# A change to a kernel

A Trainium2 kernel in Tile. Each change is traced through the code before it is run; then its result is given, and at the end why.

## The inputs

From the reference program:

~~~python
D_MODEL = 1024
BATCH = 1
SEQ = 1024
DEPTH = 2
GRID_W = 64
CTX_LEN = 256
M_HEADS = 4
M_HEAD_DIM = D_MODEL // 8
M_WIDTH = M_HEADS * M_HEAD_DIM
M_CONV = 5
MLSTM_CHUNK = 64
A_HEADS = 4
A_NOPE = D_MODEL // 8
A_ROPE = D_MODEL // 16
A_V = D_MODEL // 8
A_WIDTH = A_HEADS * A_V
Q_LORA = 3 * D_MODEL // 8
KV_LORA = D_MODEL // 4
A_SCALE = (A_NOPE + A_ROPE) ** -0.5
ROPE_BASE = 10000.0
Q_BLOCK = 128
MIX_WIDTH = M_WIDTH + A_WIDTH
OFF_Q = 0
OFF_K = M_WIDTH
OFF_V = 2 * M_WIDTH
OFF_O = 3 * M_WIDTH
OFF_G = 4 * M_WIDTH
OFF_CQ = OFF_G + 4 * M_HEADS
OFF_CKV = OFF_CQ + Q_LORA
OFF_KR = OFF_CKV + KV_LORA
IN_COLS = OFF_KR + A_ROPE
N_EXPERTS = 16
EXPERT_FF = D_MODEL
EC_CAPACITY = 2
ALPHA = (2 * DEPTH) ** 0.25
BETA = (8 * DEPTH) ** -0.25
kernel_name = 'hybrid_mlstm_mla_ecmoe_dit'
_drawn_inputs = setup_inputs
def setup_inputs(seed: int = 0) -> dict:
    key = jax.random.key(seed)
    ks = jax.random.split(key, 24)
    f32 = jnp.float32
    L = DEPTH
    def nrm(k, shape, scale):
        return jax.random.normal(k, shape, f32) * scale
    gate_base = jnp.concatenate([jnp.zeros((M_HEADS,), f32), jnp.linspace(3.0, 6.0, M_HEADS, dtype=f32),
                                 jnp.zeros((M_HEADS,), f32), jnp.linspace(3.0, 6.0, M_HEADS, dtype=f32)])
    return {
        'x': nrm(ks[0], (BATCH, SEQ, D_MODEL), 1.0),
        'c': nrm(ks[1], (BATCH, D_MODEL), 1.0),
        'ctx': nrm(ks[2], (BATCH, CTX_LEN, D_MODEL), 1.0),
        'c_ctx': nrm(ks[3], (D_MODEL,), 1.0),
        'w_mod': nrm(ks[4], (L, D_MODEL, 6 * D_MODEL), 0.5 * D_MODEL ** -0.5),
        'b_mod': nrm(ks[5], (L, 6 * D_MODEL), 0.02),
        'w_in': nrm(ks[6], (L, D_MODEL, IN_COLS), D_MODEL ** -0.5),
        'b_gates': gate_base + nrm(ks[7], (L, 4 * M_HEADS), 0.1),
        'conv_w': nrm(ks[8], (L, M_CONV, 2 * M_WIDTH), M_CONV ** -0.5),
        'conv_b': nrm(ks[9], (L, 2 * M_WIDTH), 0.02),
        'm_norm_w': 1.0 + nrm(ks[10], (L, M_WIDTH), 0.1),
        'q_norm_w': 1.0 + nrm(ks[11], (L, Q_LORA), 0.1),
        'kv_norm_w': 1.0 + nrm(ks[12], (L, KV_LORA), 0.1),
        'w_uq': nrm(ks[13], (L, Q_LORA, A_HEADS * (A_NOPE + A_ROPE)), Q_LORA ** -0.5),
        'w_ukv': nrm(ks[14], (L, KV_LORA, A_HEADS * (A_NOPE + A_V)), KV_LORA ** -0.5),
        'w_out': nrm(ks[15], (L, MIX_WIDTH, D_MODEL), BETA * MIX_WIDTH ** -0.5),
        'ln1_g': 1.0 + nrm(ks[16], (L, D_MODEL), 0.1),
        'ln1_b': nrm(ks[17], (L, D_MODEL), 0.02),
        'w_router': nrm(ks[18], (L, D_MODEL, N_EXPERTS), D_MODEL ** -0.5),
        'w_gate': nrm(ks[19], (L, N_EXPERTS, D_MODEL, EXPERT_FF), D_MODEL ** -0.5),
        'w_up': nrm(ks[20], (L, N_EXPERTS, D_MODEL, EXPERT_FF), D_MODEL ** -0.5),
        'w_down': nrm(ks[21], (L, N_EXPERTS, EXPERT_FF, D_MODEL), BETA * EXPERT_FF ** -0.5),
        'ln2_g': 1.0 + nrm(ks[22], (L, D_MODEL), 0.1),
        'ln2_b': nrm(ks[23], (L, D_MODEL), 0.02),
    }
def setup_inputs(seed=0):
    import zlib
    import numpy as np
    out = dict(_drawn_inputs(seed))
    spreads = {}
    factors = {'ctx': 8.0,
     'c_ctx': 5.126,
     'b_mod': 7.525,
     'conv_w': 3.256,
     'conv_b': 8.0,
     'm_norm_w': 8.0,
     'q_norm_w': 8.0,
     'kv_norm_w': 8.0,
     'w_uq': 6.996}
    for name, (base, spread) in spreads.items():
        noise = np.random.default_rng([zlib.crc32(name.encode()), seed]).standard_normal(out[name].shape)
        drawn = base * np.exp(spread * noise) if base else spread * noise
        out[name] = __import__('jax').numpy.asarray(drawn.astype(out[name].dtype))
    for name, factor in factors.items():
        out[name] = (out[name] * factor).astype(out[name].dtype)
    return out
~~~

## The kernel

This version passes the check below. Parts that the changes do not touch are left out, as marked.

~~~python
import math
from contextlib import ExitStack
import numpy as np
import concourse.bass as bass
import concourse.tile as tile
from concourse import mybir
F32 = mybir.dt.float32
F32R = mybir.dt.float32r
BF = mybir.dt.bfloat16
I32 = mybir.dt.int32
AF = mybir.ActivationFunctionType
OP = mybir.AluOpType
AX = mybir.AxisListType
PSUM = bass.MemoryType.PSUM
D = 1024
T = 1024
TC = 256
TT = T + TC
DEPTH = 2
H = 4
NCH = TT // 128
NXC = T // 128
NE = 16
ALPHA = (2 * DEPTH) ** 0.25
A_SCALE = 192.0 ** -0.5
LN_S = math.log(128.0 ** -0.5)
OFF_Q, OFF_K, OFF_V, OFF_O, OFF_G = 0, 512, 1024, 1536, 2048
OFF_CQ, OFF_CKV, OFF_KR, IN_COLS = 2064, 2448, 2704, 2768
GROUPS = [(0, 512), (512, 512), (1024, 256)]
def rope_tables():
    half = 32
# ... lines 32 to 41 left out
class Kern:
    def __init__(self, tc, A, out):
        self.tc, self.nc, self.A, self.out = tc, tc.nc, A, out
        self.es = ExitStack()
        nc = self.nc
        def dram(name, shape, dt=F32):
            return nc.dram_tensor(name, shape, dt, kind="Internal").ap()
        self.dram = dram
        self.modd = [dram(f"modd{l}", [2, 6 * D]) for l in range(DEPTH)]
# ... lines 51 to 57 stand in the diff
        self.zd = [dram(f"zd{l}", [T, D]) for l in range(DEPTH)]
        self.zcd = dram("zcd", [TC, D])
        self.xn2d = [dram(f"xn2d{l}", [T, D]) for l in range(DEPTH)]
        self.xn2cd = dram("xn2cd", [TC, D])
    def pool(self, es, name, bufs=1, space=None, side=None):
        kw = {"reuse_waits": "tile"}
        if space is not None:
            kw["space"] = space
        if side is not None:
            kw["side"] = side
        return es.enter_context(self.tc.tile_pool(name=name, bufs=bufs, **kw))
    def mm3(self, ps, lh, ll, rh, rl, start, stop):
        mm = self.nc.tensor.matmul
        mm(ps, lh, rh, start=start, stop=False)
        mm(ps, lh, rl, start=False, stop=False)
        mm(ps, ll, rh, start=False, stop=stop)
    def hi_act(self, hi, src):
        self.nc.scalar.activation(hi, src, AF.Copy)
    def lo_dve(self, lo, src, hi):
        self.nc.vector.tensor_tensor(lo, src, hi.bitcast(F32), op=OP.subtract)
    def psum_pool(self):
        pool = self.pool(self.es, "psum", space=PSUM)
        bufs = {"A": 4, "B": 2, "C": 1, "D": 1}
        class P:
            def tile(s, shape, dt, name, tag):
                return pool.tile(shape, dt, name=tag + "_ps", tag=tag, bufs=bufs[tag])
        self.psum = P()
    def consts(self):
        nc = self.nc
        cp = self.pool(self.es, "consts")
        self.cp = cp
        jp = cp.tile([128, 128], F32, name="jp")
        nc.gpsimd.iota(jp, pattern=[[1, 128]], base=0, channel_multiplier=-1, allow_small_or_imprecise_dtypes=True)
        self.ident = cp.tile([128, 128], F32, name="ident")
        nc.vector.tensor_scalar(self.ident, jp, 0.0, None, op0=OP.is_equal)
# ... lines 93 to 96 left out
        self.ones = cp.tile([128, 128], F32, name="ones")
        nc.vector.memset(self.ones, 1.0)
        self.mhalf = cp.tile([128, 16], F32, name="mhalf")
# ... lines 100 to 118 left out
        self.modc = [cp.tile([128, 2, 6, 8], F32, name=f"modc{l}") for l in range(DEPTH)]
        self.ccr = cp.tile([128, 8, 32], F32, name="ccr")
    def rstd(self, out, var, eps, pool):
        nc = self.nc
        n = out.shape[-1]
        t = pool.tile([128, 16], F32, name="rs_t", tag="rs_t", bufs=4)
        nc.vector.tensor_scalar(t[:, :n], var, eps, None, op0=OP.add)
        nc.gpsimd.tensor_tensor(out, t[:, :n], self.mhalf[:, :n], op=OP.pow)
    def ln_stats(self, x, pool):
        nc = self.nc
        st = pool.tile([128, 2, 6], F32, name="ln_st", tag="ln_st", bufs=4)
        mv = pool.tile([128, 2], F32, name="ln_mv", tag="ln_mv", bufs=4)
        for i in range(2):
# ... lines 132 to 147 stand in the diff
        rs = pool.tile([128, 1], F32, name="ln_rs", tag="ln_rs", bufs=4)
        self.rstd(rs, mv[:, 1:2], eps, pool)
        nc.vector.tensor_scalar(out, x, mv[:, 0:1], rs, op0=OP.subtract, op1=OP.mult)
    def layer_norm_act(self, out, x, eps, pool):
        nc = self.nc
# ... lines 153 to 159 stand in the diff
        with ExitStack() as es:
            p = self.pool(es, "siluc")
            cc = p.tile([16, 128], F32, name="cc")
# ... lines 163 to 166 left out
            pt = self.psum.tile([128, 512], F32, name="pt", tag="B")
            nc.tensor.transpose(pt[:, :16], cs, self.ident[:16, :16])
            for s in range(2):
                nc.vector.tensor_copy(self.ccr[:, :, 16 * s:16 * s + 16],
# ... lines 171 to 208 stand in the diff
    def fill(self, n):
        for _ in range(n):
            next(self.filler, None)
    def mod_round(self, *a):
        for _ in self.mod_round_gen(*a):
# ... lines 214 to 220 stand in the diff
                self.layer_norm_rows(xt, xt, 1e-6, p)
                return xt
            xo = p.tile([128, 1024], F32, name="xo", tag="xo", bufs=6)
# ... lines 224 to 233 stand in the diff
                if g:
                    self.fill(self.nfill[0])
            if g == 0:
                ready()
            s = 1 if g == 2 else 0
            for kb in range(8):
# ... lines 240 to 245 stand in the diff
                self.hi_act(hh[:, kb, :], hf[:, :n])
                self.lo_dve(hl[:, kb, :], hf[:, :n], hh[:, kb, :])
            done(g)
    def w_block(self, wp, n=1024):
        hi = wp.tile([128, 8, 128], F32R, name="whi", tag="whi", bufs=2)
        lo = wp.tile([128, 8, 128], F32R, name="wlo", tag="wlo", bufs=2)
        return hi, lo
    def split_w(self, wp, raw):
        hi, lo = self.w_block(wp)
        f = "p a b -> p (a b)"
        self.hi_act(hi.rearrange(f), raw.rearrange(f))
        self.lo_dve(lo.rearrange(f), raw.rearrange(f), hi.rearrange(f))
        return hi, lo
    def load_w_in(self, l, col, wp):
# ... lines 260 to 273 stand in the diff
                     kb == 0, kb == 7)
        return ps
    def layer_cols(self, l, p, psum, tag):
        nc, A = self.nc, self.A
# ... lines 278 to 284 left out
        pt = psum.tile([128, 512], F32, name="pt", tag=tag)
        nc.tensor.transpose(pt[:, :64], rows, self.ident[:64, :64])
        cols = self.cp.tile([128, 64], F32, name=f"cols{l}")
        nc.vector.tensor_copy(cols, pt[:, :64])
        nc.vector.tensor_scalar(cols[:, 0:48], cols[:, 0:48], 0.5, None, op0=OP.mult)
        self.cols = cols
    def gates_weights(self, l, wp, pk):
        nc, A = self.nc, self.A
        wg = wp.tile([128, 8, 128], F32, name="wraw", tag="wraw", bufs=3)[:, :, :16]
        nc.sync.dma_start(wg, A["w_in"][l, :, OFF_G:OFF_G + 16].rearrange("(k p) c -> p k c", p=128))
        raw = wp.tile([128, 8, 128], F32, name="wraw", tag="wraw", bufs=3)
        nc.vector.memset(raw[:, :, 0:64], 0.0)
        nc.sync.dma_start(raw[:, :, 64:128], A["w_in"][l, :, OFF_KR:OFF_KR + 64].rearrange("(k p) c -> p k c", p=128))
        for dst, src in ((0, 0), (4, 8), (32, 4), (36, 12)):
            nc.vector.tensor_copy(raw[:, :, dst:dst + 4], wg[:, :, src:src + 4])
        bc = pk.tile([128, 1], F32, name="bgc")
        nc.vector.memset(bc, 0.0)
        for dst, src in ((0, 0), (4, 8), (32, 4), (36, 12)):
            nc.sync.dma_start(bc[dst:dst + 4, :], A["b_gates"][l, src:src + 4].unsqueeze(1))
        return self.split_w(wp, raw), bc
# ... lines 305 to 313 stand in the diff
        nc.sync.dma_start(sw[96:128, :], GT[64:96, 0:T])
        rc = p.tile([128, 2, T], F32, name="krc")
        nc.sync.dma_start(rc[kp, 0, :], A["rope_c"][kp, :])
        nc.sync.dma_start(rc[kp, 1, :], A["rope_s"][kp, :])
        kr = GT
# ... lines 319 to 337 left out
        def sm(name, shape=(128, 2, 40)):
# ... lines 339 to 342 left out
        nc.scalar.activation(ex, ab, AF.Exp, scale=-1.0)
        nc.scalar.activation(lg, ex, AF.Ln, bias=1.0)
# ... lines 345 to 349 left out
        B, BL = sm("g_B"), sm("g_BL")
# ... lines 351 to 401 left out
        pm = psum.tile([128, 512], F32, name="gp", tag=tag2)
# ... lines 403 to 410 left out
    def conv_silu(self, w, groups, bi, out, p, psum, tag):
        nc = self.nc
        praw = self.pt.tile([128, 1288], F32, name="praw", tag="praw", bufs=1)
        for a in (0, 1026, 1284):
            nc.gpsimd.memset(praw[:, a:a + 2], 0.0)
        if 2 not in groups:
# ... lines 417 to 425 stand in the diff
        nc.vector.tensor_scalar(y[:, :n], praw[:, 0:n], tap(0), self.cols[:, 40 + bi:41 + bi], op0=OP.mult, op1=OP.add)
        for j in range(1, 5):
            nc.vector.scalar_tensor_tensor(y[:, :n], praw[:, j:j + n], tap(j), y[:, :n], op0=OP.mult, op1=OP.add)
        th = praw
        nc.scalar.activation(th[:, :n], y[:, :n], AF.Tanh)
        nc.vector.scalar_tensor_tensor(out[:, 0:1024], th[:, 0:1024], 1.0, y[:, 0:1024], op0=OP.add, op1=OP.mult)
# ... lines 432 to 434 left out
    def mlstm_head(self, l, h, wp, p, psum, ctx_out):
        nc = self.nc
        AFC = AF.Copy
        qg = (0, 1, 2) if ctx_out else (0, 1)
        kT = self.pt.tile([128, TT], F32, name="kT", tag="kT", bufs=2)
        vT = self.pt.tile([128, TT], F32, name="vT", tag="vT", bufs=1)
# ... lines 441 to 454 stand in the diff
        Cf = p.tile([128, NCH, 129], F32, name="Cf", tag="Cf", bufs=1)
        Cb = p.tile([128, NCH, 129], F32, name="Cb", tag="Cb", bufs=1)
        for c in (8, 9, 0, 1, 2, 3, 4, 5, 6, 7):
            cs = slice(c * 128, (c + 1) * 128)
            tp = psum.tile([128, 512], F32, name="tp", tag="B")
            nc.tensor.transpose(tp[:, 0:128], kT[:, cs], self.ident)
            nc.tensor.transpose(tp[:, 128:256], vT[:, cs], self.ident)
# ... lines 462 to 482 left out
        for c0, nq in ((0, 4), (4, 4), (8, 2)):
# ... lines 484 to 532 left out
            for i in range(nq):
                hc = hb[:, c0 + i, :]
                nc.vector.tensor_scalar(hc, hc, mv[:, i, 0:1], rs[:, i:i + 1], op0=OP.subtract, op1=OP.mult)
                nc.tensor.transpose(ht[:, i * 128:(i + 1) * 128], hc, self.ident)
            mo = p.tile([128, 512], F32, name="mo", tag="mo", bufs=1)
            nc.vector.scalar_tensor_tensor(mo[:, :n], ht[:, :n], self.cols[:, 48 + h:49 + h], oT[:, t0:t0 + n],
                                           op0=OP.mult, op1=OP.mult)
# ... lines 540 to 593 stand in the diff
            self.hi_act(outh[:, :, t0:t0 + n], x[:, :nb, :n])
            self.lo_dve(outl[:, :, t0:t0 + n], x[:, :nb, :n], outh[:, :, t0:t0 + n])
    def softmax_tile(self, qh, ql, ST, HI, KRh, KRl, knh, knl, es_, h, i, keys, pa, psum):
        nc = self.nc
        nk = len(keys)
        qs = slice(i * 128, (i + 1) * 128)
# ... lines 600 to 603 left out
            s_ = psum.tile([128, 512], F32, name="ss", tag="A")
# ... lines 605 to 633 left out
        nc, A = self.nc, self.A
# ... lines 635 to 638 left out
        for kb in range(2):
# ... lines 640 to 649 left out
    def phase_mla(self, l, ctx_out, el):
        nc, A = self.nc, self.A
        AFC = AF.Copy
        psum = self.psum
        with ExitStack() as es:
# ... lines 655 to 685 left out
                    ps = psum.tile([128, 512], F32, name="pk", tag="A")
# ... lines 687 to 694 left out
                ps = psum.tile([128, 512], F32, name="pk", tag="A")
# ... lines 696 to 709 left out
            def prep_rope(g, j):
# ... lines 711 to 734 left out
                ST = []
# ... lines 736 to 754 left out
            def weights(g, h, i0, q):
                HI, ST = rope[g, h // 2]
# ... lines 757 to 761 left out
                pv = psum.tile([128, 512], F32, name="pv", tag="D")
                hs = slice(h * 128, (h + 1) * 128)
                for k2 in range(0, len(kbs), 2):
                    pt = psum.tile([128, 512], F32, name="pt", tag="B")
# ... lines 766 to 796 left out
            for n, (g, h, i0) in enumerate(pairs):
# ... lines 798 to 803 left out
                t0, nn = GROUPS[g]
                if i0 + 2 == nn // 128:
                    nc.scalar.dma_start(self.mixd[l][512 + h * 128:512 + (h + 1) * 128, t0:t0 + nn], ao[:, :nn])
    def row(self, p, name, src, n=D, parts=128):
        t = p.tile([parts, n], F32, name=name)
        self.nc.sync.dma_start(t, src.to_broadcast([parts, n]))
        return t
    def shift_scale(self, out, pt, l, s, kb):
        for k in range(4):
            self.nc.scalar.activation(out[:, k, :], pt[:, k * 128:(k + 1) * 128], AF.Identity,
# ... lines 814 to 823 stand in the diff
        AFC = AF.Copy
        tp = self.pool(es_keep, f"tk{l}")
        self.tkp = tp
# ... lines 827 to 834 left out
        self.ring = self.pool(es_keep, f"ring{l}", side="right")
        psum = self.psum
        self.sel = {}
        with ExitStack() as es:
            p = self.pool(es, f"om{l}")
            n_tiles = NCH if ctx_out else NXC
            mixes = {}
            def load_mix(i):
                if i >= n_tiles:
                    return
                mixes[i] = mx = p.tile([128, 8, 128], F32, name="omx", tag="omx", bufs=2)
# ... lines 846 to 853 stand in the diff
                self.hi_act(wh[:, kb, :], raw)
                self.lo_dve(wl[:, kb, :], raw, wh[:, kb, :])
            wr = p.tile([128, 8, NE], F32, name="wr")
            nc.sync.dma_start(wr, A["w_router"][l].rearrange("(k p) e -> p k e", p=128))
            wrs, wrb = {}, {}
            for s in ((0, 1) if ctx_out else (0,)):
# ... lines 860 to 863 left out
                pb = psum.tile([128, 512], F32, name="pl", tag="C")
# ... lines 865 to 873 left out
            def project(tiles):
                ops = []
                for i in tiles:
# ... lines 877 to 882 left out
                    ops.append((mh, ml, [psum.tile([128, 512], F32, name="py", tag="A") for _ in range(2)]))
# ... lines 884 to 889 left out
            self.filler = self.mod_steps([(l + 1, 1), (l + 1, 2)] if l + 1 < DEPTH else [], self.ring, p, psum, "A", "mraw", 8)
            pys = project([0, 1])
            for i in range(n_tiles):
                s, ii = (0, i) if i < NXC else (1, i - NXC)
                if i == NXC:
                    self.sel[0] = self.topk(0, 8, 128, tp, psum)
# ... lines 896 to 901 stand in the diff
                for hf in range(2):
                    hs = slice(hf * 512, (hf + 1) * 512)
                    nc.vector.tensor_tensor(z[:, hs], py[hf], rows[s][:, hs], op=OP.mult)
                nc.vector.scalar_tensor_tensor(z, xt, ALPHA, z, op0=OP.mult, op1=OP.add)
                x1 = p.tile([128, 1024], F32, name="ox1", tag="ox1", bufs=2)
                self.affine_norm(x1, z, 1e-5, lng, lnb, p)
                nc.scalar.activation(xt, x1, AFC, scale=ALPHA)
# ... lines 909 to 915 left out
                for q in range(2):
                    pt = psum.tile([128, 512], F32, name="pt", tag="B")
# ... lines 918 to 920 left out
                    hv = hT[:, 4 * q:4 * q + 4, :].rearrange("p a b -> p (a b)")
# ... lines 922 to 925 left out
                pl = psum.tile([128, 512], F32, name="pl", tag="C")
# ... lines 927 to 937 left out
                pa = psum.tile([128, 512], F32, name="pl", tag="D")
# ... lines 939 to 985 left out
        pt = psum.tile([128, 512], F32, name="tkp", tag="B")
# ... lines 987 to 1028 left out
        pt = psum.tile([128, 512], F32, name="pkp", tag="C")
# ... lines 1030 to 1033 left out
        a = p.tile([128, 5], F32, name=f"pk{s}", tag="pk", bufs=3)
# ... lines 1035 to 1046 left out
    def phase_moe(self, l, ctx_out):
        nc, A = self.nc, self.A
        AFC = AF.Copy
        psum, tkp = self.psum, self.tkp
        with ExitStack() as es:
            p = self.pool(es, f"mm{l}")
            md = self.modd[l]
            SL, AUX = self.sel[0]
            g5 = self.row(p, "g5", md[0:1, 5 * D:6 * D])
            if ctx_out:
                SLc, AUXc = self.sel[1]
                g5c = p.tile([128, 256], F32, name="g5c")
                for j in range(4):
# ... lines 1060 to 1080 stand in the diff
                lw = p.tile([128, 8, 128], F32R, name=name + "l", tag=name + "l", bufs=2)
                f = "p a b -> p (a b)"
                for q in range(2):
                    pt = psum.tile([128, 512], F32, name="mt", tag="D" if ctx_out or q else "C")
                    for k in range(4):
                        kb = 4 * q + k
                        nc.tensor.transpose(pt[:, k * 128:(k + 1) * 128], src[:, kb * 128:(kb + 1) * 128], self.ident)
                    hv, lv = h[:, 4 * q:4 * q + 4, :].rearrange(f), lw[:, 4 * q:4 * q + 4, :].rearrange(f)
# ... lines 1089 to 1208 left out
        nc, A = self.nc, self.A
# ... lines 1210 to 1219 left out
    def phase_in(self, l, ctx_out, el):
        nc, A = self.nc, self.A
        ps = self.psum
        with ExitStack() as es:
# ... lines 1224 to 1226 left out
            with ExitStack() as e2:
                p0 = self.pool(e2, f"pb{l}")
                if l == 0:
                    loaded = {}
                    def load(i):
                        xt = loaded[i] = p0.tile([128, 1024], F32, name="xt", tag="xt", bufs=10)
                        src = A["x"][0, i * 128:(i + 1) * 128, :] if i < NXC else \
# ... lines 1234 to 1239 left out
                else:
                    lng = self.row(p0, "l2g", A["ln2_g"][l - 1:l, :])
                    lnb = self.row(p0, "l2b", A["ln2_b"][l - 1:l, :])
                    def rows(i):
                        src = self.zd[l - 1][i * 128:(i + 1) * 128, :] if i < NXC else \
                            self.zcd[(i - NXC) * 128:(i - NXC + 1) * 128, :]
                        z = p0.tile([128, 1024], F32, name="nz", tag="nz", bufs=3)
                        nc.sync.dma_start(z, src)
                        xt = p0.tile([128, 1024], F32, name="xt", tag="xt", bufs=3)
                        self.affine_norm(xt, z, 1e-5, lng, lnb, p0, True)
# ... lines 1250 to 1266 stand in the diff
                self.gates_kr(l, (gps, gw[1]), pg, pk, ps, "B")
            pl = self.pool(el, f"pl{l}")
            with ExitStack() as e2:
                p = self.pool(e2, f"pm{l}")
                self.pt = self.pool(e2, f"pt{l}")
                for h in range(H):
                    self.mlstm_head(l, h, w, p, ps, ctx_out)
# ... lines 1274 to 1277 left out
        A = self.A
# ... lines 1279 to 1287 left out
        for l, src in ((0, src0), (1, src1)):
# ... lines 1289 to 1308 left out
    A = {k: nc.dram_tensor(k, v.shape, mybir.dt.from_np(v.dtype), kind="ExternalInput").ap() for k, v in arrays.items()}
# ... lines 1310 to 1314 left out
~~~

## The check

Each version is built for the chip and then run in the instruction-level simulator with its race detector on. The run must end, and the outputs must be finite and agree with the reference within bounds. A version can fail by a data race, a semaphore race, a deadlock, NaN or inf, wrong values, a read of memory that it has not written, or a refusal by the build. The simulator fills memory that was never written with NaN and refuses most reads of bytes that still belong to an earlier tile. Tile gives a tile its slot at its first write; tiles of one tag take their slots in the order in which the code first writes them, while other ready work may be reordered; a deadlock over slots is found when the kernel is built.

## Change 1, to the kernel above

~~~diff
--- before.py
+++ after.py
@@ -51,7 +51,6 @@
         self.mixd = [dram(f"mixd{l}", [D, TT]) for l in range(DEPTH)]
         self.cqd = [dram(f"cqd{l}", [640, TT]) for l in range(DEPTH)]
         self.krd = [dram(f"krd{l}", [2, 64, TT]) for l in range(DEPTH)]
-        self.rrd = [dram(f"rrd{l}", [2, TT]) for l in range(DEPTH)]
         self.mxd = [dram(f"mxd{l}", [2, 4, TT]) for l in range(DEPTH)]
         self.wtd = [dram(f"wtd{l}", [2, 4, TT]) for l in range(DEPTH)]
         self.xcur = dram("xcur", [TT, D])
@@ -132,16 +131,13 @@
             nc.vector.bn_stats(st[:, i, :], x[:, i * 512:(i + 1) * 512])
         nc.vector.bn_aggr(mv, st.rearrange("p a b -> p (a b)"))
         return mv
-    def ln_stats_act(self, x, junk, pool):
-        nc = self.nc
-        st = pool.tile([128, 2], F32, name="la_st", tag="la_st", bufs=4)
-        mv = pool.tile([128, 3], F32, name="la_mv", tag="la_mv", bufs=4)
-        nc.scalar.activation(junk, x, AF.Identity, accum_out=st[:, 0:1])
-        nc.vector.tensor_scalar(mv[:, 2:3], st[:, 0:1], -1.0 / D, None, op0=OP.mult)
-        nc.scalar.activation(junk, x, AF.Square, bias=mv[:, 2:3], accum_out=st[:, 1:2])
-        nc.vector.tensor_scalar(mv[:, 0:1], st[:, 0:1], 1.0 / D, None, op0=OP.mult)
-        nc.vector.tensor_scalar(mv[:, 1:2], st[:, 1:2], 1.0 / D, None, op0=OP.mult)
-        return mv
+    def ln_stats_act(self, x, junk, eps, pool):
+        nc = self.nc
+        st = pool.tile([128, 3], F32, name="la_st", tag="la_st", bufs=4)
+        nc.scalar.activation(junk, x, AF.Identity, scale=-1.0 / D, accum_out=st[:, 0:1])
+        nc.scalar.activation(junk, x, AF.Square, bias=st[:, 0:1], accum_out=st[:, 1:2])
+        nc.vector.tensor_scalar(st[:, 2:3], st[:, 1:2], 1.0 / D, eps, op0=OP.mult, op1=OP.add)
+        return st[:, 0:1], st[:, 2:3]
     def layer_norm_rows(self, out, x, eps, pool):
         nc = self.nc
         mv = self.ln_stats(x, pool)
@@ -153,7 +149,7 @@
         mv = self.ln_stats(x, pool)
         rs = pool.tile([128, 2], F32, name="ln_rs2", tag="ln_rs2", bufs=4)
         self.rstd(rs[:, 0:1], mv[:, 1:2], eps, pool)
-        nc.vector.scalar_tensor_tensor(rs[:, 1:2], mv[:, 0:1], -1.0, rs[:, 0:1], op0=OP.mult, op1=OP.mult)
+        self.last_ln = nc.vector.scalar_tensor_tensor(rs[:, 1:2], mv[:, 0:1], -1.0, rs[:, 0:1], op0=OP.mult, op1=OP.mult)
         nc.scalar.activation(out, x, AF.Identity, bias=rs[:, 1:2], scale=rs[:, 0:1])
     def silu_c(self):
         nc, A = self.nc, self.A
@@ -171,38 +167,47 @@
                                       pt[:, 8 * s:8 * s + 8].unsqueeze(2).to_broadcast([128, 8, 16]))
     def mod_round_gen(self, l, r, wpool, p, psum, tag, rtag="wraw", bufs=3):
         nc, A = self.nc, self.A
-        bm = p.tile([128, 512], F32, name="bm", tag="bmr", bufs=2)
+        r, half = r if isinstance(r, tuple) else (r, None)
+        w, base = (512, r * 2048) if half is None else (256, r * 2048 + half * 1024)
+        bm = p.tile([128, 512], F32, name="bm", tag="bmr", bufs=2)[:, :w]
         b = A["b_mod"]
         for j in range(4):
-            nc.sync.dma_start(bm[32 * j:32 * j + 32, :],
-                              b[l:l + 1, r * 2048 + j * 512:r * 2048 + (j + 1) * 512].to_broadcast([32, 512]))
-        pm = psum.tile([128, 512], F32, name="pm", tag=tag)
+            nc.sync.dma_start(bm[32 * j:32 * j + 32, :], b[l:l + 1, base + j * w:base + (j + 1) * w].to_broadcast([32, w]))
+        pm = psum.tile([128, 512], F32, name="pm", tag=tag)[:, :w]
+        nj = 1024 // w
         for kb in range(8):
-            for hf in range(2):
+            for hf in range(4 // nj):
                 raw = wpool.tile([128, 1024], F32, name=rtag, tag=rtag, bufs=bufs)
-                c0 = r * 2048 + hf * 1024
+                c0 = base + hf * 1024
                 nc.sync.dma_start(raw, A["w_mod"][l, kb * 128:(kb + 1) * 128, c0:c0 + 1024])
-                for jj in range(2):
-                    j = 2 * hf + jj
-                    nc.tensor.matmul(pm[32 * j:32 * j + 32, :], self.ccr[:, kb, :], raw[:, jj * 512:(jj + 1) * 512],
+                for jj in range(nj):
+                    j = nj * hf + jj
+                    nc.tensor.matmul(pm[32 * j:32 * j + 32, :], self.ccr[:, kb, :], raw[:, jj * w:(jj + 1) * w],
                                      start=(kb == 0), stop=(kb == 7), skip_group_check=True)
-                if l or r:
-                    yield
-        mr = p.tile([128, 512], F32, name="mr", tag="bmr", bufs=2)
+                yield
+        mr = p.tile([128, 512], F32, name="mr", tag="bmr", bufs=2)[:, :w]
         nc.vector.tensor_tensor(mr, pm, bm, op=OP.add)
-        for s in range(2):
-            nc.sync.dma_start(self.modd[l][s, r * 2048:(r + 1) * 2048].rearrange("(j n) -> j n", j=4),
-                              mr[16 * s:16 * s + 97:32, :])
+        if r:
+            for s in range(2):
+                nc.sync.dma_start(self.modd[l][s, r * 2048:(r + 1) * 2048].rearrange("(j n) -> j n", j=4),
+                                  mr[16 * s:16 * s + 97:32, :])
+        nq = w // 128
         pt = psum.tile([128, 512], F32, name="pm", tag=tag)
-        for q in range(4):
+        for q in range(nq):
             nc.tensor.transpose(pt[:, q * 128:(q + 1) * 128], mr[:, q * 128:(q + 1) * 128], self.ident)
         mc = self.modc[l]
-        pv = pt.rearrange("p (q j r) -> p r j q", q=4, j=4)
+        ms = slice(2 * r, 2 * r + 2) if half is None else slice(2 * r + half, 2 * r + half + 1)
+        pv = pt[:, :w].rearrange("p (q j r) -> p r j q", q=nq, j=4)
         for s in range(2):
-            nc.vector.tensor_copy(mc[:, s, 2 * r:2 * r + 2, :].rearrange("p m (j q) -> p (m j) q", q=4), pv[:, 16 * s])
-        if r != 1:
+            nc.vector.tensor_copy(mc[:, s, ms, :].rearrange("p m (j q) -> p (m j) q", q=nq), pv[:, 16 * s])
+        if r != 1 and half != 0:
             m = 1 if r == 0 else 4
             nc.vector.tensor_scalar(mc[:, :, m, :], mc[:, :, m, :], 1.0, None, op0=OP.add)
+        if r == 0 and half == 0:
+            sh = mc[:, :, 0, :]
+            hv, lv = (t[2][:, :, 256:258].rearrange("p k s -> p s k") for t in (self.hTh, self.hTl))
+            self.hi_act(hv, sh)
+            self.lo_dve(lv, sh, hv)
     def mod_steps(self, lr, wpool, p, psum, tag, rtag, bufs):
         for l, r in lr:
             yield from self.mod_round_gen(l, r, wpool, p, psum, tag, rtag, bufs)
@@ -214,7 +219,9 @@
             pass
     def make_hT(self, l, xrows, hp, p, psum, tag, ready, done):
         nc = self.nc
-        self.hTh, self.hTl = [], []
+        cols = [n + 2 * (self.fold and g == 2) for g, (_, n) in enumerate(GROUPS)]
+        self.hTh = [hp.tile([128, 8, n], F32R, name=f"hTh{g}") for g, n in enumerate(cols)]
+        self.hTl = [hp.tile([128, 8, n], F32R, name=f"hTl{g}") for g, n in enumerate(cols)]
         def normed(i):
             xt = xrows(i)
             if l == 0:
@@ -224,10 +231,7 @@
             self.layer_norm_act(xo, xt, 1e-6, p)
             return xo
         for g, (t0, n) in enumerate(GROUPS):
-            hh = hp.tile([128, 8, n], F32R, name=f"hTh{g}")
-            hl = hp.tile([128, 8, n], F32R, name=f"hTl{g}")
-            self.hTh.append(hh)
-            self.hTl.append(hl)
+            hh, hl = self.hTh[g], self.hTl[g]
             xn = []
             for i in range(t0 // 128, (t0 + n) // 128):
                 xn.append(normed(i))
@@ -240,6 +244,12 @@
                 pt = psum.tile([128, 512], F32, name="pt", tag=tag)
                 for i, xo in enumerate(xn):
                     nc.tensor.transpose(pt[:, i * 128:(i + 1) * 128], xo[:, kb * 128:(kb + 1) * 128], self.ident)
+                if self.fold:
+                    sc = self.modc[l][:, s, 1, kb:kb + 1]
+                    nc.scalar.activation(hh[:, kb, :n], pt[:, :n], AF.Copy, scale=sc)
+                    nc.vector.scalar_tensor_tensor(hl[:, kb, :n], pt[:, :n], sc, hh[:, kb, :n].bitcast(F32), op0=OP.mult,
+                                                   op1=OP.subtract)
+                    continue
                 hf = p.tile([128, 512], F32, name="hf", tag="hf", bufs=4)
                 nc.scalar.activation(hf[:, :n], pt[:, :n], AF.Identity, bias=self.modc[l][:, s, 0, kb:kb + 1],
                                      scale=self.modc[l][:, s, 1, kb:kb + 1])
@@ -260,14 +270,24 @@
         raw = wp.tile([128, 8, 128], F32, name="wraw", tag="wraw", bufs=3)
         self.nc.sync.dma_start(raw, self.A["w_in"][l, :, col:col + 128].rearrange("(k p) c -> p k c", p=128))
         return self.split_w(wp, raw)
-    def p_block(self, w, groups, evac, psum, tag):
+    def p_block(self, w, groups, evac, psum, tag, half=1.0):
         self.fill(self.nfill[1])
+        if self.fold:
+            groups = (2, 0, 1)
+        bt = None
         for g in groups:
             t0, n = GROUPS[g]
-            evac(g, t0, n, self.p_group(w, g, psum, tag))
+            ps = self.p_group(w, g, psum, tag)
+            if self.fold and g == 2:
+                bt = self.shift_product(ps, half)
+            evac(g, t0, n, ps, bt[:, g // 2:g // 2 + 1] if bt is not None else 0.0)
+    def shift_product(self, ps, half):
+        bt = self.cp.tile([128, 2], F32, name="shp", tag="shp", bufs=4)
+        self.nc.scalar.activation(bt, ps[:, 256:258], AF.Copy, scale=half)
+        return bt
     def p_group(self, w, g, psum, tag):
         hi, lo = w
-        n = GROUPS[g][1]
+        n = self.hTh[g].shape[-1]
         ps = psum.tile([128, 512], F32, name="pp", tag=tag)
         for kb in range(8):
             self.mm3(ps[:, :n], hi[:, kb, :], lo[:, kb, :], self.hTh[g][:, kb, :], self.hTl[g][:, kb, :],
@@ -305,9 +325,15 @@
     def gates_kr(self, l, gw, p, pk, psum, tag2):
         nc, A = self.nc, self.A
         gps, bc = gw
+        bcs = [bc, bc, bc]
+        if self.fold:
+            bt = self.shift_product(gps[2], 1.0)
+            bs = p.tile([128, 2], F32, name="bcs")
+            nc.vector.tensor_tensor(bs, bt, bc.to_broadcast([128, 2]), op=OP.add)
+            bcs = [bs[:, g // 2:g // 2 + 1] for g in range(3)]
         GT = p.tile([128, TT], F32, name="GT")
         for g, (t0, n) in enumerate(GROUPS):
-            nc.scalar.activation(GT[:, t0:t0 + n], gps[g][:, :n], AF.Identity, bias=bc, scale=1.0)
+            nc.scalar.activation(GT[:, t0:t0 + n], gps[g][:, :n], AF.Identity, bias=bcs[g], scale=1.0)
         kp = slice(64, 128)
         sw = p.tile([128, T], F32, name="krs")
         nc.sync.dma_start(sw[64:96, :], GT[96:128, 0:T])
@@ -417,9 +443,9 @@
             n = 1024
         else:
             n = 1282
-        def evac(g, t0, nn, ps):
+        def evac(g, t0, nn, ps, b):
             o = 2 + t0 if g < 2 else 1028
-            nc.scalar.activation(praw[:, o:o + nn], ps[:, :nn], AF.Copy)
+            nc.scalar.activation(praw[:, o:o + nn], ps[:, :nn], AF.Identity, bias=b)
         self.p_block(w, groups, evac, psum, tag)
         tap = lambda j: self.cols[:, j * 8 + bi:j * 8 + bi + 1]
         y = self.pt.tile([128, 1284], F32, name="cy", tag="cy", bufs=1)
@@ -441,14 +467,14 @@
         qT = self.pt.tile([128, TT], F32, name="qT", tag="qT", bufs=2)
         oT = self.pt.tile([128, TT], F32, name="oT", tag="oT", bufs=1)
         self.conv_silu(self.load_w_in(l, OFF_K + h * 128, wp), (0, 1, 2), 4 + h, kT, p, psum, "A")
-        def evac_v(g, t0, n, ps):
-            nc.scalar.activation(vT[:, t0:t0 + n], ps[:, :n], AFC)
+        def evac_v(g, t0, n, ps, b):
+            nc.scalar.activation(vT[:, t0:t0 + n], ps[:, :n], AF.Identity, bias=b)
         self.p_block(self.load_w_in(l, OFF_V + h * 128, wp), (0, 1, 2), evac_v, psum, "A")
         self.conv_silu(self.load_w_in(l, OFF_Q + h * 128, wp), qg, h, qT, p, psum, "A")
-        def evac_o(g, t0, n, ps):
-            nc.scalar.activation(oT[:, t0:t0 + n], ps[:, :n], AF.Tanh, scale=0.5)
+        def evac_o(g, t0, n, ps, b):
+            nc.scalar.activation(oT[:, t0:t0 + n], ps[:, :n], AF.Tanh, bias=b, scale=0.5)
             nc.vector.tensor_scalar(oT[:, t0:t0 + n], oT[:, t0:t0 + n], 0.5, 0.5, op0=OP.mult, op1=OP.add)
-        self.p_block(self.load_w_in(l, OFF_O + h * 128, wp), qg, evac_o, psum, "A")
+        self.p_block(self.load_w_in(l, OFF_O + h * 128, wp), qg, evac_o, psum, "A", 0.5)
         col = lambda t, d, c: t[:, d, h * NCH + c:h * NCH + c + 1]
         vn = p.tile([128, NCH, 129], F32, name="vn", tag="vn", bufs=1)
         nc.gpsimd.memset(vn[:, :, 128:129], 1.0)
@@ -540,54 +566,41 @@
             nc.sync.dma_start(self.mixd[l][h * 128:(h + 1) * 128, t0:t0 + n], mo[:, :n])
     def latents(self, l, wp, pk, pl, p2, psum, ctx_out):
         nc = self.nc
-        ss = pk.tile([128, 2, NCH], F32, name="l_ss")
-        nc.vector.memset(ss, 1.0)
-        first = [True, True]
         for b in (3, 4, 0, 1, 2):
             col = OFF_CQ + b * 128
-            a = 1 if b >= 3 else 0
-            gs = (0, 1, 2) if (ctx_out or a) else (0, 1)
+            gs = (0, 1, 2) if (ctx_out or b >= 3) else (0, 1)
             w = self.load_w_in(l, col, wp)
-            def evac(g, t0, n, ps):
+            def evac(g, t0, n, ps, b_):
                 t = pl.tile([128, 512], F32, name="lt", tag="lt", bufs=2)
-                tv = t[:, :n]
-                nc.scalar.activation(tv, ps[:, :n], AF.Copy)
-                nc.scalar.dma_start(self.cqd[l][b * 128:(b + 1) * 128, t0:t0 + n], tv)
-                sq = pl.tile([128, 512], F32, name="lsq", tag="lsq", bufs=1)
-                nc.vector.tensor_tensor(sq[:, :n], tv, tv, op=OP.mult)
-                pt = psum.tile([128, 512], F32, name="lp", tag="B")
-                c0, nt = t0 // 128, n // 128
-                for i in range(nt):
-                    nc.tensor.matmul(pt[:, i:i + 1], sq[:, i * 128:(i + 1) * 128], self.ones[:, 0:1], start=True,
-                                     stop=True)
-                o = ss[:, a, c0:c0 + nt]
-                if first[a]:
-                    nc.vector.tensor_copy(o, pt[:, :nt])
-                else:
-                    nc.vector.tensor_tensor(o, o, pt[:, :nt], op=OP.add)
+                nc.scalar.activation(t[:, :n], ps[:, :n], AF.Identity, bias=b_)
+                nc.scalar.dma_start(self.cqd[l][b * 128:(b + 1) * 128, t0:t0 + n], t[:, :n])
             self.p_block(w, gs, evac, psum, "A")
-            first[a] = False
             if b == 0:
                 self.prep_kv(l, p2)
-            if b in (4, 2):
-                r = pk.tile([128, 2, NCH], F32, name="l_r", tag="l_r", bufs=2)
-                nc.vector.tensor_scalar(r[:, 1], ss[:, a], 1.0 / (256 if a else 384), 1e-6, op0=OP.mult, op1=OP.add)
-                nc.gpsimd.tensor_tensor(r[:, 0], r[:, 1], self.mhalf[:, :NCH], op=OP.pow)
-                pt = psum.tile([128, 512], F32, name="lp", tag="B")
-                nc.tensor.transpose(pt[:NCH, :128], r[:, 0], self.ident)
-                rr = pk.tile([NCH, 128], F32, name="l_rr", tag="l_rr", bufs=1)
-                nc.scalar.activation(rr, pt[:NCH, :128], AF.Copy)
-                nc.scalar.dma_start(self.rrd[l][a].rearrange("(c t) -> c t", t=128), rr)
     def rms_norm_T(self, l, a, nb, wcol, groups, outh, outl, p):
         nc = self.nc
         b0 = 3 * a
         for g in groups:
             t0, n = GROUPS[g]
-            x = p.tile([128, 3, 512], F32, name="rn_x", tag="rn_x", bufs=1)
+            x = p.tile([128, 3, 512], F32, name="rn_x", tag="rn_x", bufs=2)
             nc.sync.dma_start(x[:, :nb, :n],
                               self.cqd[l][b0 * 128:(b0 + nb) * 128, t0:t0 + n].rearrange("(b p) t -> p b t", p=128))
-            rb = p.tile([128, 512], F32, name="rn_r", tag="rn_r", bufs=2)
-            nc.sync.dma_start(rb[:, :n], self.rrd[l][a:a + 1, t0:t0 + n].to_broadcast([128, n]))
+            sq = p.tile([128, 2, 512], F32, name="rn_q", tag="rn_q", bufs=1)[:, :, :n]
+            nc.scalar.activation(sq, x[:, :2, :n], AF.Square)
+            nc.vector.tensor_tensor(sq[:, 0, :], sq[:, 0, :], sq[:, 1, :], op=OP.add)
+            if nb == 3:
+                nc.scalar.activation(sq[:, 1, :], x[:, 2, :n], AF.Square)
+                nc.vector.tensor_tensor(sq[:, 0, :], sq[:, 0, :], sq[:, 1, :], op=OP.add)
+            nt = n // 128
+            pt = self.psum.tile([128, 512], F32, name="lp", tag="B")
+            for i in range(nt):
+                nc.tensor.matmul(pt[:, i:i + 1], sq[:, 0, i * 128:(i + 1) * 128], self.ones[:, 0:1], start=True, stop=True)
+            r = p.tile([128, 2, 4], F32, name="rn_r", tag="rn_r", bufs=2)
+            nc.vector.tensor_scalar(r[:, 0, :nt], pt[:, :nt], 1.0 / (128 * nb), 1e-6, op0=OP.mult, op1=OP.add)
+            nc.gpsimd.tensor_tensor(r[:, 1, :nt], r[:, 0, :nt], self.mhalf[:, :nt], op=OP.pow)
+            rb = self.psum.tile([128, 512], F32, name="lp", tag="B")
+            for i in range(nt):
+                nc.tensor.transpose(rb[:, i * 128:(i + 1) * 128], r[:, 1, i:i + 1].to_broadcast([128, 128]), self.ident)
             for b in range(nb):
                 nc.vector.scalar_tensor_tensor(x[:, b, :n], x[:, b, :n], self.cols[:, wcol + b:wcol + b + 1], rb[:, :n],
                                                op0=OP.mult, op1=OP.mult)
@@ -814,10 +827,15 @@
                                       bias=self.modc[l][:, s, 3, kb + k:kb + k + 1], scale=self.modc[l][:, s, 4, kb + k:kb + k + 1])
     def affine_norm(self, out, x, eps, wrow, brow, p, act=False):
         nc = self.nc
-        mv = self.ln_stats_act(x, out, p) if act else self.ln_stats(x, p)
         rs = p.tile([128, 1], F32, name="ln_rs", tag="ln_rs", bufs=4)
-        self.rstd(rs, mv[:, 1:2], eps, p)
-        nc.vector.scalar_tensor_tensor(out, x, mv[:, 0:1], wrow, op0=OP.subtract, op1=OP.mult)
+        if act:
+            mean, var = self.ln_stats_act(x, out, eps, p)
+            nc.gpsimd.tensor_tensor(rs, var, self.mhalf[:, :1], op=OP.pow)
+        else:
+            mv = self.ln_stats(x, p)
+            mean = mv[:, 0:1]
+            self.rstd(rs, mv[:, 1:2], eps, p)
+        nc.vector.scalar_tensor_tensor(out, x, mean, wrow, op0=OP.add if act else OP.subtract, op1=OP.mult)
         nc.vector.scalar_tensor_tensor(out, out, rs, brow, op0=OP.mult, op1=OP.add)
     def phase_out(self, l, ctx_out, xsrc, es_keep):
         nc, A = self.nc, self.A
@@ -846,8 +864,10 @@
                 nc.sync.dma_start(mx, self.mixd[l][:, i * 128:(i + 1) * 128].rearrange("(k p) t -> p k t", p=128))
             load_mix(0)
             load_mix(1)
-            wh = p.tile([128, 8, 1024], F32R, name="woh")
-            wl = p.tile([128, 8, 1024], F32R, name="wol")
+            wo = ExitStack()
+            pw = self.pool(wo, f"wo{l}", side="right")
+            wh = pw.tile([128, 8, 1024], F32R, name="woh")
+            wl = pw.tile([128, 8, 1024], F32R, name="wol")
             for kb in range(8):
                 raw = self.ring.tile([128, 1024], F32, name="mraw", tag="mraw", bufs=8)
                 nc.sync.dma_start(raw, A["w_out"][l, kb * 128:(kb + 1) * 128, :])
@@ -896,6 +916,9 @@
                 if i > 2:
                     self.fill(4)
                 py = pys[i] if i < 2 else project([i])[0]
+                if i == n_tiles - 1:
+                    wo.close()
+                    self.split = self.pool(es_keep, f"split{l}", side="right")
                 xt = p.tile([128, 1024], F32, name="oxt", tag="oxt", bufs=2)
                 nc.sync.dma_start(xt, xsrc(i))
                 z = p.tile([128, 1024], F32, name="oz", tag="oz", bufs=2)
@@ -1060,21 +1083,24 @@
                     nc.sync.dma_start(g5c[32 * j:32 * j + 32, :],
                                       md[1:2, 5 * D + j * 256:5 * D + (j + 1) * 256].to_broadcast([32, 256]))
                 zc = self.zcd.rearrange("t (j n) -> (t j) n", j=4)
-            deep = 0 if ctx_out else 17
-            ring2 = self.pool(es, f"ring2{l}") if deep else None
+            rings = [(self.ring, "mraw", 8), (self.split, "mraw1", 8)]
+            if not ctx_out:
+                rings.append((self.pool(es, f"ring2{l}"), "mraw2", 9))
+            rings = [r for r in rings for _ in range(r[2])]
             nraw = [0]
             def wsplit(src):
-                n = nraw[0] % (8 + deep)
+                ring, tag, bufs = rings[nraw[0] % len(rings)]
                 nraw[0] += 1
-                if n < 8:
-                    raw = self.ring.tile([128, 1024], F32, name="mraw", tag="mraw", bufs=8)
+                raw = ring.tile([128, 1024], F32, name=tag, tag=tag, bufs=bufs)
+                nc.sync.dma_start(raw, src)
+                hi = self.split.tile([128, 1024], F32R, name="mhi", tag="mhi", bufs=4)
+                lo = self.split.tile([128, 1024], F32R, name="mlo", tag="mlo", bufs=4)
+                self.hi_act(hi, raw)
+                if nraw[0] <= 4:
+                    with self.tc.issue_after(self.last_ln.ins):
+                        self.lo_dve(lo, raw, hi)
                 else:
-                    raw = ring2.tile([128, 1024], F32, name="mraw2", tag="mraw2", bufs=deep)
-                nc.sync.dma_start(raw, src)
-                hi = p.tile([128, 1024], F32R, name="mhi", tag="mhi", bufs=4)
-                lo = p.tile([128, 1024], F32R, name="mlo", tag="mlo", bufs=4)
-                self.hi_act(hi, raw)
-                self.lo_dve(lo, raw, hi)
+                    self.lo_dve(lo, raw, hi)
                 return raw, hi, lo
             def tsplit(src, name):
                 h = p.tile([128, 8, 128], F32R, name=name + "h", tag=name + "h", bufs=2)
@@ -1250,17 +1276,20 @@
                         if i < NXC:
                             nc.sync.dma_start(self.xcur[i * 128:(i + 1) * 128, :], xt)
                         return xt
-                rs = [(0, 1), (0, 2), (1, 0)] if l == 0 else []
+                self.fold = l == 0
+                rs = [(0, (0, 0)), (0, 1), (0, 2), (1, 0)] if l == 0 else []
                 self.filler = self.mod_steps(rs, w, w, ps, "C", "wraw", 3)
-                self.nfill = (2, 3) if l == 0 else (2, 0)
+                self.nfill = (2, 5) if l == 0 else (2, 0)
                 gw, gps = [], []
                 def ready():
                     if l == 0:
-                        self.mod_round(l, 0, p0, p0, ps, "C", "mw", 8)
+                        self.mod_round(l, (0, 1), p0, p0, ps, "C", "mw", 8)
+                        gw.extend(self.gates_weights(l, w, pk))
                         for i in range(4, NCH):
                             load(i)
                     self.layer_cols(l, p0, ps, "B")
-                    gw.extend(self.gates_weights(l, w, pk))
+                    if l:
+                        gw.extend(self.gates_weights(l, w, pk))
                 self.make_hT(l, rows, hp, p0, ps, "A", ready, lambda g: gps.append(self.p_group(gw[0], g, ps, "A")))
             with ExitStack() as e2:
                 pg = self.pool(e2, f"pg{l}")
~~~

### Trace

**Step 1. The hunks in order.**
- `rrd` is removed.
- `ln_stats_act` now returns a negated mean and variance plus eps, in `la_st` [128,3].
- `layer_norm_act` stores `self.last_ln`.
- `mod_round_gen` accepts a half round (w = 256), yields on every trip, writes `modd` only for r > 0, and puts shift columns into `hTh[2]`/`hTl[2]`.
- `make_hT` creates the tiles early, with 258 columns in group 2, and has a folded evacuation.
- `p_block`/`p_group`/`shift_product` run group order 2, 0, 1, with `shp` bufs 4. The evac functions take a bias.
- `latents` loses its statistics; `rms_norm_T` computes them, with two PSUM "B" tiles per group.
- `affine_norm` follows the new statistics.
- `phase_out` moves `woh`/`wol` to a right-side pool, closed at the last tile; `split` opens after it.
- `wsplit` rotates over three rings and uses `issue_after`.
- `phase_in` changes the filler list, `nfill` and the order inside `ready`.

**Step 2. Statistics.** `scale=-1.0 / D, accum_out=st[:, 0:1]` gives -mean. Square with that bias sums (x - mean)², and the tensor_scalar makes var + eps. `affine_norm` uses `OP.add if act`, so x + (-mean), and the power takes `var` directly, so eps is counted once. Each of the three columns is written before it is read. The values agree with the old form.

**Step 3. The half round's indices.** For (0, 1): base = 1024, w = 256, nj = 4, and hf runs once. j = 0..3 writes `pm[32*j:32*j+32, :]`, four distinct quadrants of one bank. Each has its own start at kb = 0, and the Trainium skill states that a first matmul clears the bits of its bank × quadrants only, so the four do not disturb each other.
`nq` = 2; pt[p, q·128+32j+r] is viewed with 2·4·32 = 256. `mc[:, s, 1:2, :]` becomes (p, 4, 2), matching `pv[:, 16*s]`, and chunk 2j+q equals column j·256+q·128. `+1` runs for half = 1 on m = 1 and is skipped for half = 0. For a full round, nj = 2, hf = 0, 1 and nq = 4, as before.

**Step 4. Are the shift columns written before group 2 is multiplied?** The filler's first round has 8 yields. Group 0 does no fill. Group 1 fills 4 × 2 = 8 times, reaching kb = 7's yield. The first tile of group 2 makes the ninth `next`, which runs the tail: `mr`, the transposes, `hi_act(hv, sh)`, `lo_dve(lv, sh, hv)`. `done(2)` follows the kb loop, so `p_group` with n = 258 reads columns 256:258 already written; kb writes 0:256. `hTh` is a full list before any of this. hv is [128,2,8], as is sh. 258 fp32 columns fit a 512-column bank.

**Step 5. Is scale ready earlier?** `ready()` runs `mod_round(l, (0, 1), ...)` to its end before the group 0 kb loop reads `modc[l][:, s, 1, ...]`. That round uses "C" and releases it before the filler starts. The filler's pm and pt take "C" in turn: pt's first write waits only for pm's reader `mr`.
`gates_weights` now precedes `layer_cols`; it reads nothing from `cols`.

**Step 6. The folded product.** hh is the rounded pt·sc and hl is pt·sc - hh: one PSUM input, one SBUF input and a pointer scalar, which VectorE allows. The product lacks W·shift; column 256+s of group 2 holds it for stream s. Groups 0 and 1 take `bt[:, 0:1]`, group 2 `bt[:, 1:2]`, matching `s = 1 if g == 2`.
Order (2, 0, 1) makes bt before any use. Tanh has scale 0.5 and bias 0.5·bt, correct. Convolution pads at 0:2, 1026:1028 and 1284:1286 stay zero, since the bias is applied only inside the copied ranges. `gates_kr` adds bt to `bc` with a broadcast of matching shape. In layer 1, `fold` is false and the bias is 0.0.
Forcing group 2 would be only extra work if layer 0 had no context output. The driver lines are left out, but `xcur` and `zcd` carry context to layer 1 through `rows`, so layer 0 evidently produces it.

**Step 7. Filler exhaustion.** There are 8+16+16+16 = 56 yields. `make_hT` supplies 12, leaving 45 calls counting the last tail, so nine `p_block`s at 5 each out of 21. The rounds finish inside the third head, while `w` is open. The old plan needed 48-12+1 = 37 calls, 13 blocks at 3 each, so "C" is held over fewer heads than before.

**Step 8. `modd` columns 0:2048.** These are no longer written. The visible reads of `md` start at 5·D. Gate rows in `phase_out` are left out; their use of columns below 2048 is not visible.

**Step 9. `rms_norm_T`.** For nb = 2, squares of two blocks are added; for nb = 3 the third overwrites slot 1 after slot 0 has absorbed it, and Tile orders that reuse. The sum matmuls give tokens on partitions, divided by 128·nb = 256 or 384. GpSimd's power has SBUF operands only.
The transpose of a step-0 broadcast gives out[m, n] = r[n], the row wanted on every partition. Could the two "B" slots jam? Group 0 takes pt then rb; group 1's pt waits for the old pt's tensor_scalar, its rb for the old multiplications, neither of which depends on a later tile. The multiplication reads x from SBUF and rb from PSUM, only one PSUM tensor. The removed `rrd` has no visible remaining reader.

**Step 10. Pools.** `wo` holds 2·8·1024·4 = 65536 bytes per partition. `split` holds 8·4096 + 8·4096 = 65536, the same region. `wo.close()` comes after the last `project`, with `reuse_waits: "tile"` leaving matmul readers to be waited on. Right-side nesting is ring, wo, then ring, split.
In layer 1's MoE, old use was 32 + 68 + 32 = 132 KiB; new is 32 + 64 + 36 = 132 KiB. Layer 0 grows by 32 KiB and `rms_norm_T` by 6 KiB (+6 x, +4 squares, -4 old row, plus 64 bytes); totals there cannot be formed.

**Step 11. `issue_after`.** It needs `self.last_ln` in layer 0, where `make_hT` takes the `layer_norm_rows` branch. The phase_out normalisation call is in left-out lines 909 to 915, so the attribute's setting is not visible. The edge itself points from later VectorE work to an earlier VectorE instruction, so it forms no cycle by itself.

**Step 12. Weighing.** No printed line yields a fault. The riskiest new access is the read of columns 256:258 in `p_group` for group 2; the ninth fill, at the first tile of group 2, closes it before `done(g)`. The remaining doubt is space in layer 0 and the unseen setting of `last_ln`, both of which would be build refusals. The forecast is a pass.

Verdict before the run: it passes the check (chance of passing: 77 in 100).

### Result

The version passed the check.

## Why change 1 passed

A near version read memory that it had not written, or went out of bounds:

~~~text
RuntimeError: Attempt to read data for sbuf tensor hTh2_123 (id: 27) accessed memory that's partially uninitialized
~~~

From that version to this one (the hunks that bear on the fault; 7 others are left out):

~~~diff
--- before.py
+++ after.py
@@ -1286,13 +1280,15 @@
                 rs = [(0, (0, 0)), (0, 1), (0, 2), (1, 0)] if l == 0 else []
                 self.filler = self.mod_steps(rs, w, w, ps, "C", "wraw", 3)
-                self.nfill = (1, 3) if l == 0 else (2, 0)
+                self.nfill = (2, 5) if l == 0 else (2, 0)
                 gw, gps = [], []
                 def ready():
                     if l == 0:
                         self.mod_round(l, (0, 1), p0, p0, ps, "C", "mw", 8)
+                        gw.extend(self.gates_weights(l, w, pk))
                         for i in range(4, NCH):
                             load(i)
                     self.layer_cols(l, p0, ps, "B")
-                    gw.extend(self.gates_weights(l, w, pk))
+                    if l:
+                        gw.extend(self.gates_weights(l, w, pk))
                 self.make_hT(l, rows, hp, p0, ps, "A", ready, lambda g: gps.append(self.p_group(gw[0], g, ps, "A")))
             with ExitStack() as e2:
~~~

The place most easily broken is columns 256:258 of `hTh[2]` and `hTl[2]`. In layer 0 the group 2 loop writes only `hh[:, kb, :n]` with n = 256. The last two columns are written only by the tail of the half round (0, (0, 0)), `self.hi_act(hv, sh)` and `self.lo_dve(lv, sh, hv)`. `p_group` takes `n = self.hTh[g].shape[-1]`, so it reads all 258.

That half round yields 8 times, so its tail runs on the ninth `next`. The line that keeps it right is `self.nfill = (2, 5) if l == 0 else (2, 0)`: group 1 fills 4 × 2 = 8, and the first tile of group 2 makes the ninth, before `done(2)`.

The near version had `(1, 3)`: 4 + 2 = 6 calls before `done(2)`, so the tail had not run when the product was issued. Its message names `hTh2_123` as "partially uninitialized", which fits the two missing columns; it does not name the reader, likely the matmul in `p_group`. Tile orders a read only after writes already in the program, so a write issued later does not help. The deciding rule, that this read of unwritten bytes of `hTh2` is refused, comes from the message; the counts come from the code.

On a chip. No chip run of this version is shown, and a pass in the simulator leaves that open.

The trace in hindsight. Step 4 decided it: 8 yields, 8 fills in group 1, the tail on the ninth call. The near version, with 6 calls, failed exactly there. Step 6 has two slips. The first is "bias 0.5·bt". The bias is `bt` itself, which `shift_product` has already scaled by `half` = 0.5; the conclusion stands. The second is that `xcur` carries context to layer 1 through `rows`: the printed `rows` of layer 1 reads `zd` and `zcd`, and only writes `xcur`, for `i < NXC`, so of the two only `zcd` is shown to bring context. The other counts recheck: 56 yields, 45 remaining calls, nine blocks of five; 132 KiB old and new.

Steps 6, 8 and 11 leaned on left-out lines (the layer 0 context output, readers of `modd` below column 2048, the setting of `last_ln`), and step 10 could not form the layer 0 total. The pass settles these for the build and simulator.

To carry over. When a generator stepped as filler writes data that later code reads, count its yields and the `next` calls made before that read; the code after the last yield needs one call more than the number of yields.
